# A change to a kernel

A Trainium2 kernel in Tile. Each change is traced through the code before it is run; then its result is given, and at the end why.

## The inputs

From the reference program:

~~~python
D_MODEL = 1024
BATCH = 1
SEQ = 256
DEPTH = 2
RWKV_HEADS = 8
RWKV_HEAD_DIM = 64
RWKV_WIDTH = RWKV_HEADS * RWKV_HEAD_DIM
DECAY_LORA = 64
AAA_LORA = 64
GATE_LORA = 128
RWKV_GN_EPS = 64e-5
RWKV_COLS = 3 * RWKV_WIDTH + DECAY_LORA + AAA_LORA + GATE_LORA
CONF_WIDTH = 256
CONF_CONV_WIDTH = 31
CONF_COLS = 2 * CONF_WIDTH
SHORT_WIDTH = 256
SHORT_CONV_WIDTH = 3
SHORT_COLS = 3 * SHORT_WIDTH
N_BRANCHES = 3
GATE_COLS = N_BRANCHES * D_MODEL
IN_COLS = RWKV_COLS + CONF_COLS + SHORT_COLS + GATE_COLS
D_FF = 2816
N_EXPERTS = 8
TOP_K = 2
EXPERT_FF = 2816
MOE_BLOCK = 256
LN_EPS = 1e-5
kernel_name = "hybrid_rwkv7_conformer_shortconv_moe_deepnorm"
~~~

The reference program's inputs, by name, type and shape:

~~~text
x: float32 [1, 256, 1024]
w_in: float32 [2, 1024, 6144]
rwkv_mu: float32 [2, 1792]
rwkv_w0: float32 [2, 512]
rwkv_w2: float32 [2, 64, 512]
rwkv_a0: float32 [2, 512]
rwkv_a2: float32 [2, 64, 512]
rwkv_g2: float32 [2, 128, 512]
rwkv_k_k: float32 [2, 512]
rwkv_k_a: float32 [2, 512]
rwkv_r_k: float32 [2, 8, 64]
rwkv_ln_g: float32 [2, 512]
rwkv_ln_b: float32 [2, 512]
rwkv_w_o: float32 [2, 512, 1024]
conf_dw: float32 [2, 31, 256]
conf_dw_b: float32 [2, 256]
conf_ln_g: float32 [2, 256]
conf_ln_b: float32 [2, 256]
conf_w_o: float32 [2, 256, 1024]
short_dw: float32 [2, 3, 256]
short_w_o: float32 [2, 256, 1024]
w_out: float32 [2, 1024, 1024]
ln1_g: float32 [2, 1024]
ln1_b: float32 [2, 1024]
ffn_w_gate: float32 [1, 1024, 2816]
ffn_w_up: float32 [1, 1024, 2816]
ffn_w_down: float32 [1, 2816, 1024]
moe_router: float32 [1, 1024, 8]
moe_w_gate: float32 [1, 8, 1024, 2816]
moe_w_up: float32 [1, 8, 1024, 2816]
moe_w_down: float32 [1, 8, 2816, 1024]
ln2_g: float32 [2, 1024]
ln2_b: float32 [2, 1024]
~~~

## The kernel

This version passes the check below. Parts that the changes do not touch are left out, as marked.

~~~python
import math
from contextlib import ExitStack
import numpy as np
import concourse.bass as bass
import concourse.bacc as bacc
import concourse.tile as tile
from concourse import mybir
from concourse.bass_utils import run_bass_kernel_spmd
F32 = mybir.dt.float32
F32R = mybir.dt.float32r
U32 = mybir.dt.uint32
I32 = mybir.dt.int32
# ... lines 13 to 15 left out
PSUM = bass.MemoryType.PSUM
D = 1024
T = 256
DEPTH = 2
NH = 8
CH = 4
FF = 2816
NE = 8
NJ = FF // 256
# ... lines 25 to 49 left out
NPAR = _n
def pack(inp):
# ... lines 52 to 54 left out
    def proj(w, pairs):
        for a, b in pairs:
            u = np.stack([w[:, c * 128:(c + 1) * 128].reshape(8, 128, 128) for c in (a, b)])
            units.append(u.transpose(2, 0, 1, 3).reshape(128, 2048))
    def outs(w, kt):
        n = 16 // kt
        u = w.reshape(kt, 128, 8 // n, n, 128).transpose(2, 1, 3, 0, 4)
        for g in range(8 // n):
            units.append(u[g].reshape(128, 2048))
    def rows(w):
        k = w.shape[0] // 256
        u = w.reshape(k, 2, 128, 1024).transpose(0, 2, 1, 3)
        for g in range(k):
            units.append(u[g].reshape(128, 2048))
    for l in range(DEPTH):
# ... lines 70 to 79 left out
        if l % 2 == 0:
# ... lines 81 to 84 left out
            for j in range(NJ):
                units.append(gu[2 * j].reshape(128, 2048))
                units.append(gu[2 * j + 1].reshape(128, 2048))
                units.append(dn[j].reshape(128, 2048))
        else:
            for e in range(NE):
# ... lines 91 to 94 left out
                for j in range(NJ):
                    units.append(gu[j, 0].reshape(128, 2048))
                    units.append(gu[j, 1].reshape(128, 2048))
                    units.append(dn[j].reshape(128, 2048))
# ... lines 99 to 101 left out
    par = np.empty((128, DEPTH, NPAR), np.float32)
    for l in range(DEPTH):
# ... lines 104 to 108 left out
        par[:, l, :] = np.concatenate(cols, axis=1)
    lora = np.stack([np.concatenate([np.concatenate([f["rwkv_w2"][l], f["rwkv_a2"][l]], axis=0),
# ... lines 111 to 113 left out
    arr = {
        "xtok": x.reshape(2, 128, D),
        "xT": x.T.reshape(8, 128, T).transpose(1, 0, 2),
        "wst": wst, "par": par, "lora": lora, "lnp": lnp, "router": router,
    }
    return {k: np.ascontiguousarray(v) for k, v in arr.items()}
class Net:
    A_TAGS = ("a", "Pi", "QR", "XV", "r", "k", "kk", "v", "RH")
    def __init__(self, ctx, tc, A, out, dbg=None, stop=None):
# ... lines 123 to 126 left out
        self.cst = ctx.enter_context(tc.tile_pool(name="cst", bufs=1))
        self.act = ctx.enter_context(tc.tile_pool(name="act", bufs=1))
        self.ring = ctx.enter_context(tc.tile_pool(name="ring", bufs=RING))
# ... lines 130 to 144 left out
    def fetch(self, src=None):
# ... lines 146 to 150 left out
        w = self.A["wst"][self.unit] if src is None else src
        if self.unit in CUT:
            for h in range(2):
                s = slice(h * 1024, (h + 1) * 1024)
# ... lines 155 to 159 left out
    def pick(self, pools, i):
        i %= sum(n for _, n in pools)
# ... lines 162 to 165 left out
    def split(self, src):
        pool = self.pick(self.hls, self.nhl)
        self.nhl += 1
        with ExitStack() as es:
# ... lines 170 to 173 left out
            self.nc.scalar.copy(hi, src)
            lo = pool.tile([128, 1024], F32R, name="lo")
            self.nc.vector.tensor_sub(lo, src, hi)
# ... lines 177 to 186 left out
    def after(self, n, ins):
        self.gates.append((self.nhl + n, ins))
# ... lines 189 to 194 left out
    def hilo(self, pool, src, shape, name, bufs=None):
        hi = pool.tile(shape, F32R, name=name + "h", bufs=bufs)
        lo = pool.tile(shape, F32R, name=name + "l", bufs=bufs)
        self.nc.scalar.copy(hi, src)
        self.nc.vector.tensor_sub(lo, src, hi)
        return hi, lo
    def constants(self):
        with self.tc.tile_pool(name="tmpc", bufs=1, side="right") as tp:
            self.constants_(tp)
    def constants_(self, tp):
# ... lines 205 to 207 left out
        self.ident = cst.tile([128, 128], F32, name="ident")
        nc.vector.tensor_scalar(self.ident, jp, 0.0, None, op0=OP.is_equal)
# ... lines 210 to 219 left out
        half = tp.tile([128, 1], F32, name="half")
        nc.vector.tensor_scalar(half, pf, 64.0, None, op0=OP.is_ge)
        sf = tp.tile([128, 1], F32, name="sf")
        self.stt(sf, half, -64.0, pf)
        mask = self.mc.tile([128, 128], F32, name="mask")
# ... lines 225 to 236 left out
        m1 = self.mc.tile([128, 64], F32, name="m1")
        m2 = self.mc.tile([128, 64], F32, name="m2")
        s2 = tp.tile([128, 1], F32, name="s2")
        t2 = tp.tile([128, 64], F32, name="t2")
        nc.vector.tensor_scalar(s2, sb, 2.0, None, op0=OP.is_ge)
        nc.vector.tensor_scalar(t2, tb, 2.0, None, op0=OP.is_ge)
        nc.vector.tensor_scalar(m2, t2, s2, None, op0=OP.is_gt)
        nc.vector.tensor_scalar(m1, tb, sb, None, op0=OP.is_gt)
        nc.vector.tensor_sub(m1, m1, m2)
        self.m1, self.m2 = m1, m2
        self.od = self.mc.tile([128, 1], F32, name="od")
        nc.vector.tensor_single_scalar(ci, si, 1, op=OP.bitwise_and)
        nc.vector.tensor_copy(self.od, ci)
        self.ev = self.mc.tile([128, 1], F32, name="ev")
        nc.vector.tensor_scalar(self.ev, self.od, -1.0, 1.0, op0=OP.mult, op1=OP.add)
        self.nev = self.mc.tile([128, 1], F32, name="nev")
        nc.vector.tensor_scalar(self.nev, self.ev, -1.0, None, op0=OP.mult)
        eyei = tp.tile([128, 256], I32, name="eyei")
        nc.gpsimd.iota(eyei, pattern=[[1, 16], [-1, 16]], base=0, channel_multiplier=0)
        self.eye = self.mc.tile([128, 16, 16], F32, name="eye")
        nc.vector.tensor_scalar(self.eye.rearrange("p a b -> p (a b)"), eyei, 0.0, None, op0=OP.is_equal)
        self.bd = self.mc.tile([128, 128], F32, name="bd")
        nc.vector.memset(self.bd, 0.0)
        nc.vector.memset(self.bd[0:64, 0:64], 1.0)
        nc.vector.memset(self.bd[64:128, 64:128], 1.0)
        self.bdm = self.mc.tile([128, 128], F32, name="bdm")
        nc.vector.tensor_scalar(self.bdm, self.bd, 1.0 / 64.0, None, op0=OP.mult)
        self.hs = self.mc.tile([128, 4, 8], F32, name="hs")
        nc.vector.memset(self.hs, 0.0)
        for i in range(4):
            for s in range(2):
                nc.vector.memset(self.hs[64 * s:64 * s + 64, i, 2 * i + s:2 * i + s + 1], 1.0)
        self.hsm = self.mc.tile([128, 4, 8], F32, name="hsm")
        nc.vector.tensor_scalar(self.hsm, self.hs, 1.0 / 64.0, None, op0=OP.mult)
        pt = self.pb()
        self.hsT = self.mc.tile([8, 4, 128], F32, name="hsT")
        for i in range(4):
            nc.tensor.transpose(pt[0:8, i * 128:(i + 1) * 128], self.hs[:, i, :], self.ident)
        nc.scalar.copy(self.hsT.rearrange("p a b -> p (a b)"), pt[0:8, :])
        self.onc = self.mc.tile([128, 128], F32, name="onc")
        nc.vector.memset(self.onc, 1.0 / 256.0)
        self.rst = self.mc.tile([128, 256], F32, name="rst")
        nc.vector.memset(self.rst, 1.0)
        nc.vector.memset(self.rst.rearrange("p (c t) -> p c t", t=64)[:, :, 0:1], 0.0)
        self.Sbd = [self.mc.tile([128, 4, 2, 64], F32, name=f"Sbd{i}") for i in range(2)]
        for t in self.Sbd:
            nc.vector.memset(t, 0.0)
        self.eps = cst.tile([128, 2], F32, name="eps")
        nc.vector.memset(self.eps[:, 0:1], LN_EPS)
        nc.vector.memset(self.eps[:, 1:2], GN_EPS)
    def params(self):
        nc = self.nc
        self.par = self.mc.tile([128, DEPTH, NPAR], F32, name="par")
        nc.gpsimd.dma_start(self.par, self.A["par"])
        self.omu = self.mc.tile([128, DEPTH, 18], F32, name="omu")
        nc.vector.tensor_scalar(self.omu[:, :, 0:14], self.par[:, :, 0:14], -1.0, 1.0, op0=OP.mult, op1=OP.add)
        ka = PAR["k_a"][0]
        nc.vector.tensor_scalar(self.omu[:, :, 14:18], self.par[:, :, ka:ka + 4], -1.0, 1.0, op0=OP.mult, op1=OP.add)
    def p(self, l, name, i):
        c = PAR[name][0] + i
        return self.par[:, l, c:c + 1]
    def start(self):
        nc, A = self.nc, self.A
        raw = self.ring.tile([128, 2048], F32, name="raw")
        w = A["wst"][0]
        self.unit = 1
        with self.tc.tile_pool(name="xin", bufs=1) as xp:
            xf = xp.tile([128, 8, T], F32, name="xf")
            nc.sync.dma_start(raw[:, 0:1024], w[:, 0:1024])
            for g in range(2):
                nc.sync.dma_start(xf[:, 4 * g:4 * g + 4], A["xT"][:, 4 * g:4 * g + 4])
            nc.sync.dma_start(raw[:, 1024:2048], w[:, 1024:2048])
            self.first = [self.split(raw[:, 0:1024])]
            self.xTh = self.act.tile([128, 8, T], F32R, name="xTh")
            self.xTl = self.act.tile([128, 8, T], F32R, name="xTl")
            for g in range(2):
                s = slice(4 * g, 4 * g + 4)
                nc.scalar.copy(self.xTh[:, s], xf[:, s])
                nc.vector.tensor_sub(self.xTl[:, s], xf[:, s], self.xTh[:, s])
            self.first.append(self.split(raw[:, 1024:2048]))
    def proj(self, region, hl):
        hi, lo = hl
        for k in range(8):
            s = slice(k * 128, (k + 1) * 128)
            self.mm3(region, hi[:, s], lo[:, s], self.xTh[:, k], self.xTl[:, k], k == 0, k == 7)
    def proj2(self):
        ps = self.pa()
        first, self.first = self.first, None
        for c, hl in enumerate(first or self.halves()):
            self.proj(ps[:, c * 256:(c + 1) * 256], hl)
        return ps
    def proj2_steps(self):
        ps = self.pa()
        for c, hl in enumerate(self.halves()):
            self.proj(ps[:, c * 256:(c + 1) * 256], hl)
            yield
        return ps
    def mixer(self, l):
        nc, tc = self.nc, self.tc
        other = self.fill(l)
        def step(n=1):
            for _ in range(n):
                next(other, None)
        W, WA_ = self.rwb, self.rw
        def t4(name, dt=F32, bufs=None):
            return (WA_ if name in self.A_TAGS else W).tile([128, 4, T], dt, name=name, bufs=bufs)
        dst = {"r": t4("r"), "k": t4("k"), "v": t4("v")}
        wa = W.tile([128, T], F32, name="Ls")
        pg = W.tile([128, T], F32, name="Tm")
        def shifted(ps, ct):
            t = W.tile([128, T], F32, name="sh", bufs=2)
            nc.gpsimd.memset(t[:, 0:1], 0.0)
            nc.scalar.activation(t[:, 1:T], ps[:, 0:T - 1], AF.Copy, scale=self.p(l, "mu", ct))
            o = wa if ct == WA else pg if ct == PG else dst["rkv"[ct // 4]][:, ct % 4, :]
            self.stt(o, ps, self.omu[:, l, ct:ct + 1], t)
        a = t4("a")
        P = W.tile([128, 16, 65], F32, name="P")
        Pi = t4("Pi")
        g = t4("g")
        def lora_part():
            nc.scalar.activation(wa[0:64], wa[0:64], AF.Tanh)
            nc.scalar.activation(pg, pg, AF.Sigmoid)
            sig = t4("tmp", bufs=2)
            cs = t4("tmp", bufs=2)
# ... lines 361 to 368 stand in the diff
                                         bias=self.p(l, "a0", i + j))
                    nc.scalar.activation(sig[:, i + j], pss[1][:, j * T:(j + 1) * T], AF.Sigmoid,
                                         bias=self.p(l, "w0", i + j))
                    nc.vector.tensor_tensor_scan(cs[:, i + j], self.rst, sig[:, i + j], 0.0, OP.mult, OP.add)
            for i in range(0, 4, 2):
                ps = self.pb()
                for j in range(2):
                    nc.tensor.matmul(ps[:, j * T:(j + 1) * T],
                                     lhsT=lora[:, 512 + (i + j) * 128:512 + (i + j + 1) * 128],
                                     rhs=pg, start=True, stop=True)
                nc.scalar.copy(g[:, i:i + 2].rearrange("p a t -> p (a t)"), ps)
            nc.gpsimd.memset(P[:, :, 0:1], 1.0)
            csv = cs.rearrange("p a (c t) -> p (a c) t", t=64)
            nc.scalar.activation(P[:, :, 1:65], csv, AF.Exp, scale=-EDEC)
            nc.scalar.activation(Pi, cs, AF.Exp, scale=EDEC)
        for pair in PROJ_A:
            ps = self.proj2()
            if pair[0] == WA:
                lora = self.ring.tile([128, 2048], F32, name="raw")[:, 0:1024]
                nc.sync.dma_start(lora, self.A["lora"][l])
                if l == 0:
                    self.params()
                    self.constants()
            for c, ct in enumerate(pair):
                shifted(ps[:, c * T:(c + 1) * T], ct)
            if pair[0] == WA:
                lora_part()
        r, k, v = dst["r"], dst["k"], dst["v"]
        self.dump(f"r{l}", r)
        self.dump(f"k{l}", k)
        self.dump(f"v{l}", v)
        self.dump(f"g{l}", g)
        kk = t4("kk")
        sq = t4("tmp", bufs=2)
        for i in range(4):
            nc.vector.tensor_scalar(kk[:, i], k[:, i], self.p(l, "k_k", i), None, op0=OP.mult)
            nc.scalar.activation(sq[:, i], k[:, i], AF.Square, scale=self.p(l, "k_k", i))
        ps = self.pb()
        for i in range(4):
            nc.tensor.matmul(ps[0:8, 0:T], lhsT=self.hs[:, i], rhs=sq[:, i], start=i == 0, stop=i == 3)
        d2 = W.tile([8, T], F32, name="d2")
# ... lines 410 to 416 stand in the diff
            t = W.tile([128, T], F32, name="sh", bufs=2)
            nc.vector.tensor_scalar(t, a[:, i], self.p(l, "k_a", i), self.omu[:, l, 14 + i:15 + i],
                                    op0=OP.mult, op1=OP.add)
            nc.vector.tensor_mul(k[:, i], k[:, i], t)
        nc.vector.tensor_mul(a, a, kk)
        nc.vector.tensor_mul(a, a, Pi)
        av = a.rearrange("p a (c t) -> p a c t", t=64)
        for i in range(0, 4, 2):
            ps = self.pb()
# ... lines 426 to 437 stand in the diff
        PC = W.tile([128, 4, CH], F32, name="PC")
        nc.vector.tensor_copy(PC, Pv[:, :, :, 64])
# ... lines 440 to 456 stand in the diff
                nc.tensor.matmul(ps[:, j * T:(j + 1) * T], lhsT=self.bd, rhs=rr[:, i + j], start=True, stop=True)
# ... lines 458 to 487 stand in the diff
        self.stt(Ls, y[:, :, 0:16], self.nev, y[:, :, 16:32], OP.mult, OP.subtract)
        Tm = W.tile([128, 16, 16], F32, name="Tm")
        nc.vector.tensor_copy(Tm, self.eye)
        tmp = W.tile([128, 256], F32, name="tmpT")
        for t in range(1, 16):
            tv = tmp[:, 0:t * t].rearrange("p (s j) -> p s j", s=t)
            nc.vector.tensor_mul(tv, Ls[:, t:t + 1, 0:t].to_broadcast([128, t, t]),
                                 Tm[:, 0:t, 0:t].rearrange("p j s -> p s j"))
            nc.vector.tensor_reduce(Tm[:, t, 0:t], tv, axis=AX.X, op=OP.add)
        TT = WA_.tile([128, 16, 64], F32, name="r")
        TN = WA_.tile([128, 16, 64], F32, name="k")
        nc.gpsimd.memset(TT, 0.0)
        nc.gpsimd.memset(TN, 0.0)
        for dstT, view in ((TT, "p t s -> p t s"), (TN, "p t s -> p s t")):
            E = WA_.tile([128, 16, 2, 16], F32, name="RH")
            src = Tm if dstT is TT else Tm.rearrange("p t s -> p s t")
            nc.vector.tensor_scalar(E[:, :, 0], src, self.ev, None, op0=OP.mult)
            nc.vector.tensor_scalar(E[:, :, 1], src, self.od, None, op0=OP.mult)
            for q in range(4):
                s = slice(32 * q, 32 * q + 32)
                o = dstT[s, :, 32 * (q % 2):32 * (q % 2) + 32].rearrange("p s (b t) -> p t s b", b=2)
                self.inv = nc.vector.transpose(o, E[s].rearrange("p t b s -> p t (b s)"))
        self.dump(f"TT{l}", TT)
        LT = []
# ... lines 512 to 518 stand in the diff
        def behind(n):
            with tc.issue_after(last[-1].ins):
                step(n)
        def sysmm(lhsT, rhs):
            out = []
            for b in range(2):
                ps = self.pb()
                for n in range(8):
                    for s in (slice(0, 64), slice(64, 128)):
                        ins = nc.tensor.matmul(ps[s, n * 64:(n + 1) * 64], lhsT=lhsT[s, 8 * b + n],
                                               rhs=rhs[s, 8 * b + n], start=True, stop=True)
                out.append(ps.rearrange("p (n t) -> p n t", n=8))
            last.append(ins)
            return out
        U = W.tile([128, 16, 64], F32, name="tmp", bufs=2)
        for b, ps in enumerate(sysmm(LT[0], TN)):
            nc.scalar.copy(U[:, 8 * b:8 * b + 8], ps)
        behind(STEPS[0])
        p1 = sysmm(TT, U)
        behind(STEPS[0])
        p2 = sysmm(U, TT)
        behind(STEPS[0])
        for b in range(2):
            s = slice(8 * b, 8 * b + 8)
            nc.vector.tensor_sub(TN[:, s], TN[:, s], p1[b])
            nc.vector.tensor_sub(TT[:, s], TT[:, s], p2[b])
        U = W.tile([128, 16, 64], F32, name="tmp", bufs=2)
        for b, ps in enumerate(sysmm(LT[1], TN)):
            nc.scalar.copy(U[:, 8 * b:8 * b + 8], ps)
        behind(STEPS[0])
        p2 = sysmm(U, TT)
        behind(STEPS[0])
        for b in range(2):
# ... lines 552 to 591 stand in the diff
                    else:
                        nc.vector.tensor_add(Sn[q, :, s], pv[q], S[q, :, s])
                        nc.vector.tensor_mul(Sn[q, :, s], Sn[q, :, s], pc)
# ... lines 595 to 608 stand in the diff
        self.dump(f"O{l}", O)
        fl = "p a t -> p (a t)"
        cen = t4("tmp", bufs=2)
        sq = t4("tmp", bufs=2)
        for i in range(0, 4, 2):
            ps = self.pb()
            for j in range(2):
                nc.tensor.matmul(ps[:, j * T:(j + 1) * T], lhsT=self.bdm, rhs=O[:, i + j], start=True, stop=True)
            nc.vector.tensor_sub(cen[:, i:i + 2].rearrange(fl), O[:, i:i + 2].rearrange(fl), ps)
            nc.scalar.activation(sq[:, i:i + 2], cen[:, i:i + 2], AF.Square)
        ps = self.pb()
        for i in range(4):
            nc.tensor.matmul(ps[0:8, 0:T], lhsT=self.hsm[:, i], rhs=sq[:, i], start=i == 0, stop=i == 3)
        rs = W.tile([8, T], F32, name="d2")
        nc.scalar.activation(rs, ps[0:8, 0:T], AF.Sqrt, bias=self.eps[0:8, 1:2])
        nc.vector.reciprocal(rs, rs)
        self.yah = t4("a", F32R)
        self.yal = t4("Pi", F32R)
        for i in range(0, 4, 2):
            s = slice(i, i + 2)
            ps = self.pb()
            for j in range(2):
                nc.tensor.matmul(ps[:, j * T:(j + 1) * T], lhsT=self.hsT[:, i + j], rhs=rs, start=True, stop=True)
            nc.vector.tensor_mul(cen[:, s].rearrange(fl), cen[:, s].rearrange(fl), ps)
            for j in range(i, i + 2):
                nc.vector.tensor_scalar(cen[:, j], cen[:, j], self.p(l, "ln_g", j), self.p(l, "ln_b", j),
                                        op0=OP.mult, op1=OP.add)
            nc.vector.tensor_add(cen[:, s], cen[:, s], bv[:, s])
            nc.vector.tensor_mul(cen[:, s], cen[:, s], g[:, s])
            nc.scalar.copy(self.yah[:, s], cen[:, s])
            nc.vector.tensor_sub(self.yal[:, s], cen[:, s], self.yah[:, s])
        self.dump(f"ya{l}", cen)
        self.x_old(l)
        step(1000)
    def x_old(self, l):
        self.xo = []
        for m, n in enumerate(("r", "k")):
            t = self.rw.tile([128, D], F32, name=n)
            self.nc.gpsimd.dma_start(t, (self.A["xtok"] if l == 0 else self.xsave)[m])
            self.xo.append(t)
    def fill(self, l):
# ... lines 650 to 652 left out
        with tc.tile_pool(name="fl", bufs=1) as W:
            u = W.tile([128, 2, T + 30], F32, name="u")
            nc.gpsimd.memset(u[:, :, 0:30], 0.0)
            for i, pair in enumerate(PROJ_B):
# ... lines 657 to 663 left out
            for i, pair in enumerate(PROJ_C):
                ps = yield from self.proj2_steps()
                if i < 2:
                    sg = W.tile([128, T], F32, name="sg", bufs=2)
                    nc.scalar.copy(sg, ps[:, 0:T])
# ... lines 669 to 707 left out
            for o, yh, yl in ((yc, self.ysh, self.ysl), (self.ybc, self.ych, self.ycl)):
                for hn, (hi, lo) in enumerate(self.halves()):
                    for n in range(0, 4, 2):
                        ps = self.pa()
                        for j in range(2):
                            for k in range(2):
                                s = slice(((n + j) * 2 + k) * 128, ((n + j) * 2 + k + 1) * 128)
# ... lines 715 to 717 left out
                        if o is self.ybc:
# ... lines 719 to 724 left out
    def merge(self, l):
        nc = self.nc
        mh = self.rw.tile([128, 8, T], F32R, name="QR")
        ml = self.rw.tile([128, 8, T], F32R, name="XV")
        for g in range(2):
            raw = self.fetch()
            for hn in range(2):
# ... lines 732 to 734 left out
                for j in range(2):
                    for k in range(4):
                        s = slice((j * 4 + k) * 128, (j * 4 + k + 1) * 128)
                        self.mm3(ps[:, j * T:(j + 1) * T], hi[:, s], lo[:, s], self.yah[:, k], self.yal[:, k],
                                 k == 0, k == 3)
                s = slice(n, n + 2)
                t = self.rw.tile([128, 2, T], F32, name="RH")
                nc.vector.tensor_mul(t, ps.rearrange("p (a t) -> p a t", a=2), self.ga[:, s])
                nc.vector.tensor_add(t, t, self.ybc[:, s])
                nc.scalar.copy(mh[:, s], t)
                nc.vector.tensor_sub(ml[:, s], t, mh[:, s])
        self.acc = [self.pb() for _ in range(4)]
# ... lines 747 to 754 left out
    def out_mm(self, lh, ll, hl, m, k, last, ns=(0, 1)):
        for n in ns:
            s = slice(n * 512, (n + 1) * 512)
# ... lines 758 to 765 left out
        row = self.A["lnp"][idx, j]
        self.nc.gpsimd.dma_start(t, bass.AP(tensor=row.tensor, offset=row.offset, ap=[[0, 128], [1, D]]))
    def norm(self, m, src, G, B, out=None):
        nc, cst = self.nc, self.cst
        x = self.xt[m]
        y = x if out is None else out
        st = cst.tile([128, 2, 6], F32, name="st", bufs=2)
        for n in range(2):
            s = slice(n * 512, (n + 1) * 512)
            if src is not None:
                self.stt(x[:, s], self.xo[m][:, s], ALPHA, src[n])
# ... lines 777 to 781 left out
        for n in range(2):
            s = slice(n * 512, (n + 1) * 512)
            self.stt(y[:, s], x[:, s], mv[:, 0:1], G[:, s], OP.subtract, OP.mult)
        nc.vector.reciprocal(rs, rs)
        for n in range(2):
            s = slice(n * 512, (n + 1) * 512)
            ins = self.stt(y[:, s], y[:, s], rs, B[:, s])
        return ins
    def to_T(self, m, dst=None):
        nc = self.nc
        if dst is None:
# ... lines 793 to 795 left out
            c = slice(m * 128, (m + 1) * 128)
            dst = self.xTh[:, :, c], self.xTl[:, :, c]
        ins = []
        for g in range(2):
            ps = self.pa()
            for j in range(4):
                k = 4 * g + j
                nc.tensor.transpose(ps[:, j * 128:(j + 1) * 128], self.xt[m][:, k * 128:(k + 1) * 128], self.ident)
            pv = ps.rearrange("p (a t) -> p a t", a=4)
            s = slice(4 * g, 4 * g + 4)
            if len(dst) == 1:
                ins.append((nc.scalar.copy, nc.vector.tensor_copy)[g](dst[0][:, s], pv))
                continue
            ins.append(nc.scalar.copy(dst[0][:, s], pv))
            nc.vector.tensor_sub(dst[1][:, s], pv, dst[0][:, s])
        return ins
    def ffn(self, l, W):
        nc = self.nc
        self.acc = None
        def down(m, j, hh, hl2, wd, ns=(0, 1)):
            for f in range(2):
                s = slice(m * 128, (m + 1) * 128)
                self.out_mm(hh[:, f, s], hl2[:, f, s], wd[f], m, 2 * j + f, 2 * NJ - 1, ns)
        todo = []
        for j in range(NJ):
            hh = W.tile([128, 2, T], F32R, name="hh", bufs=3)
            hl2 = W.tile([128, 2, T], F32R, name="hl2", bufs=3)
            for f in range(2):
# ... lines 824 to 827 left out
                nc.scalar.copy(hh[:, f], sg)
                nc.vector.tensor_sub(hl2[:, f], sg, hh[:, f])
            todo.append((j, hh, hl2, list(self.halves())))
            if self.acc is None:
                self.acc = [self.pb() for _ in range(4)]
# ... lines 833 to 841 left out
    def route_consts(self):
# ... lines 843 to 854 left out
        nc.vector.tensor_copy(self.identr, self.ident)
# ... lines 856 to 859 left out
        nc.vector.tensor_add(self.fold, self.ident[:, 0:64], self.ident[:, 64:128])
# ... lines 861 to 866 left out
        self.pos = C.tile([128, 2, NE], F32, name="pos")
# ... lines 868 to 873 left out
        ps = self.psr = self.pa()
# ... lines 875 to 878 left out
        nc, C, ps = self.nc, self.cst, self.psr
# ... lines 880 to 888 left out
    def places(self):
        nc = self.nc
        for m in range(2):
# ... lines 892 to 895 left out
            nc.vector.tensor_mul(self.pos[:, m], ps[:, 0:NE], self.sel[:, m])
    def weights(self, W):
        nc, C = self.nc, self.cst
        ps = self.pb()
# ... lines 900 to 916 left out
        self.dump("pos", self.pos)
        self.dump("wt", self.wt)
    def rank(self, cnt, W):
# ... lines 920 to 924 left out
        nc.vector.tensor_tensor(sq, key[:, None, :].to_broadcast([128, NE, NE]),
                                key[:, :, None].to_broadcast([128, NE, NE]), op=OP.is_gt)
# ... lines 927 to 929 left out
        nc.vector.tensor_tensor(self.perm, rk[:, None, :].to_broadcast([128, NE, NE]),
                                self.io8[:, :, None].to_broadcast([128, NE, NE]), op=OP.is_equal)
        nc.vector.tensor_mul(sq, self.perm, self.io8[:, None, :].to_broadcast([128, NE, NE]))
        of = C.tile([128, NE], F32, name="of")
        nc.vector.tensor_reduce(of, sq, axis=AX.X, op=OP.add)
        self.order = C.tile([128, NE], I32, name="order")
        nc.vector.tensor_copy(self.order, of)
        self.permute(self.posr, self.pos, W)
# ... lines 938 to 947 left out
    def permute(self, out, src, W):
        nc = self.nc
        t = W.tile([128, 256], F32, name="fs", bufs=2)[:, 0:128].rearrange("p (m a b) -> p m a b", m=2, a=NE)
        for m in range(2):
            nc.vector.tensor_mul(t[:, m], self.perm, src[:, m, None, :].to_broadcast([128, NE, NE]))
        nc.vector.tensor_reduce(out, t, axis=AX.X, op=OP.add)
    def one_hots(self, big, small, W):
# ... lines 955 to 957 left out
        for m in range(2):
            if big is not None:
                pos = self.posr if big else self.pos
                ins.append(nc.vector.tensor_scalar(oh[:, m, 0:128], self.slot, pos[:, m, big:big + 1], None,
                                                   op0=OP.is_equal))
            if small is not None:
                ins.append(nc.vector.tensor_scalar(oh[:, m, 128:256], self.slot2, self.posr[:, m, small:small + 1],
                                                   None, op0=OP.is_equal))
        return oh, ins
    def gather(self, oh, big, small, W):
# ... lines 968 to 973 left out
        if small:
            xs = W.tile([128, 8, 128], F32R, name="xes", bufs=2)
        def mms(kp, pool):
            ps = pool()
            for kk in range(2):
                s = slice((2 * kp + kk) * 128, (2 * kp + kk + 1) * 128)
# ... lines 980 to 984 left out
        def parts(pv, kp):
            q = slice(2 * kp, 2 * kp + 2)
            if big:
                yield xh[:, q], xl[:, q], pv[:, :, 0:128]
            if small:
                yield xs[:, q, 0:64], xs[:, q, 64:128], pv[:, :, w - 64:w]
        def highs(pv, kp):
            for hi, _, src in parts(pv, kp):
                nc.scalar.copy(hi, src)
        def lows(pv, kp):
            return [nc.vector.tensor_sub(lo, src, hi) for hi, lo, src in parts(pv, kp)]
        return ((xh, xl) if big else None), (xs if small else None), mms, highs, lows
    def expert_unit(self, r, j, c):
# ... lines 998 to 1003 left out
        src = self.A["wst"][bass.ds(self.who[r] * (3 * NJ) + (self.base + 3 * j + c), 1)]
        return src.rearrange("a p c -> p (a c)")
    def moe(self, W):
        nc, tc = self.nc, self.tc
        acc = self.macc
        u, n = self.unit, sum(n for _, n in self.rings)
# ... lines 1010 to 1015 left out
        steps = [streams[0].pop(0) for _ in range(2)]
        while streams[0] or streams[1]:
            for st in (streams[1], streams[0]):
                if st:
                    steps.append(st.pop(0))
# ... lines 1021 to 1027 left out
        def at(lag, fn):
            nonlocal seq
            seq += 1
            later.append((now + lag, seq, fn))
# ... lines 1032 to 1039 left out
        def turn(r, lag):
            oh, c = ohs[r]
            def mm():
# ... lines 1043 to 1045 left out
                def cp():
                    oht[r] = W.tile([128, T], F32R, name="oht", bufs=4)
                    nc.scalar.copy(oht[r], ps[:, 0:T])
                at(4, cp)
            at(lag, mm)
        def coming(big, small, lag, gap):
            def go():
                oh, _ = self.one_hots(big, small, W)
                xb, xs, mms, highs, lows = self.gather(oh, big is not None, small is not None, W)
                if big is not None:
                    xe[big], ohs[big] = xb, (oh, 0)
                if small is not None:
                    xe[small], ohs[small] = xs, (oh, 128)
                for kp in range(4):
                    def pe(kp=kp):
                        pv = mms(kp, self.pb)
                        at(4, lambda: highs(pv, kp))
                        at(4, lambda: lows(pv, kp))
                    at(1 + gap * kp, pe)
                for i, r in enumerate((big, small)):
                    if r is not None:
                        turn(r, 4 * gap + 2 + 2 * i)
            at(lag, go)
        def hidden_big(r, j, ps):
# ... lines 1070 to 1072 left out
            def turned():
                pt = self.pa()
                for f in range(2):
                    nc.tensor.transpose(pt[:, f * 128:(f + 1) * 128], sg[:, f * 128:(f + 1) * 128], self.ident)
                pv = pt[:, 0:256].rearrange("p (a t) -> p a t", a=2)
                def split():
                    hh = W.tile([128, 2, 128], F32R, name="hh", bufs=2)
                    hl = W.tile([128, 2, 128], F32R, name="hl2", bufs=2)
                    nc.scalar.copy(hh, pv)
                    nc.vector.tensor_sub(hl, pv, hh)
                    hid[r, j] = hh, hl
                at(3, split)
            at(1, turned)
        def hidden_small(r, j, ps):
            gu = W.tile([128, 512], F32, name="gu")
            nc.scalar.copy(gu, ps)
# ... lines 1089 to 1092 left out
            pv = pt[:, 0:256].rearrange("p (a t) -> p a t", a=4)
            def act():
                sg = W.tile([128, 2, 64], F32, name="fs", bufs=2)
                nc.scalar.activation(sg, pv[:, 0:2], AF.Silu)
                nc.vector.tensor_mul(sg, sg, pv[:, 2:4])
                def split():
                    hh = W.tile([128, 2, 128], F32R, name="hh", bufs=2)
                    nc.scalar.copy(hh[:, :, 0:64], sg)
                    nc.vector.tensor_sub(hh[:, :, 64:128], sg, hh[:, :, 0:64])
                    hid[r, j] = (hh,)
                at(2, split)
            at(3, act)
        def scatter(r, quick=False):
            y = Y.pop(r)
            d = 0 if quick else 1
            def half(n):
                s = slice(n * 512, (n + 1) * 512)
                yh = W.tile([128, 512], F32R, name="yh", bufs=2)
                yl = W.tile([128, 512], F32R, name="yl", bufs=2)
                nc.scalar.copy(yh, y[n])
                nc.vector.tensor_sub(yl, y[n], yh)
                def mm(m):
# ... lines 1115 to 1117 left out
                    at(d, lambda: self.stt(acc[:, m, s], ps, self.wtr[:, m, r:r + 1], acc[:, m, s]))
                for m in range(2):
                    at(d * (1 + 2 * m), lambda m=m: mm(m))
            at(4 * d, lambda: half(0))
            at(6 * d, lambda: half(1))
        def product(kind, rj, i, hl):
# ... lines 1124 to 1126 left out
            if kind == 0:
# ... lines 1128 to 1130 left out
                for kk in range(2):
                    k, s = 2 * i + kk, slice(kk * 512, (kk + 1) * 512)
# ... lines 1133 to 1136 left out
                if i == 3:
                    del gps[rj]
                    at(4, lambda: (hidden_big if big else hidden_small)(r, j, ps))
            else:
# ... lines 1141 to 1146 left out
                for n in range(2):
                    s = slice(n * 512, (n + 1) * 512)
# ... lines 1149 to 1159 left out
        xe[0], _, mms, highs, lows = self.gather(oh, True, False, W)
        ohs[0] = oh, 0
        for kp in range(4):
            pv = mms(kp, self.pa)
            highs(pv, kp)
            ins += lows(pv, kp)
        self.after(SPLITS[1], ins[SPLITS[4]])
        with tc.manual_schedule(engines={E.PE, E.DVE, E.Activation, E.SP}):
            raw = None
            for now, (kind, rj, i) in enumerate(halves):
# ... lines 1170 to 1174 left out
                if now == 0:
                    at(1, lambda: self.weights(W))
                    for m in range(2):
                        at(3, lambda m=m: nc.scalar.mul(acc[:, m], self.xt[m], ALPHA))
# ... lines 1179 to 1188 left out
    def spill(self, W, base, after):
# ... lines 1190 to 1192 left out
        pos = K.tile([128, 2, NE], F32, name="spos")
# ... lines 1194 to 1196 left out
        both = self.ring.tile([128, 2048], F32, name="raw")
# ... lines 1198 to 1203 left out
        ps, pt = self.pa(), self.pb()
        pr = self.psA.tile([128, 512], F32R, name="pa")
        with tc.If(most > 0):
            for m in range(2):
                nc.vector.tensor_sub(pos[:, m], self.pos[:, m], self.cap)
            nc.vector.tensor_copy(wt, self.wt)
            with tc.For_i(0, NE, 1) as e:
                nc.vector.memset(ya, 0.0)
                for m in range(2):
                    nc.vector.tensor_scalar(oh[:, m], self.slot, pos[:, m, 0:1], None, op0=OP.is_equal)
                for k in range(8):
                    for m in range(2):
                        s = slice(k * 128, (k + 1) * 128)
                        nc.tensor.matmul(ps[:, 0:128], lhsT=self.xkh[:, m, s], rhs=oh[:, m], start=m == 0, stop=False)
                        nc.tensor.matmul(ps[:, 0:128], lhsT=self.xkl[:, m, s], rhs=oh[:, m], start=False, stop=m == 1)
                    nc.scalar.copy(xe[:, k], ps[:, 0:128])
                for m in range(2):
                    nc.tensor.transpose(pr[:, m * 128:(m + 1) * 128], oh[:, m], self.identr)
                nc.scalar.copy(oht, pr[:, 0:T])
                for j in range(NJ):
                    for u in range(12):
                        src = wst[bass.ds(e * (3 * NJ) + (base + 3 * j + u // 4), 1)]
                        w = raw[u % 4]
                        nc.sync.dma_start(w, src[:, :, u % 4 * 512:(u % 4 + 1) * 512].rearrange("a p c -> p (a c)"))
# ... lines 1228 to 1231 left out
                    for f in range(2):
                        nc.tensor.transpose(pt[:, f * 128:(f + 1) * 128], sg[:, f * 128:(f + 1) * 128], self.ident)
                    nc.scalar.copy(h.rearrange("p f t -> p (f t)"), pt[:, 0:256])
# ... lines 1235 to 1238 left out
                for m in range(2):
                    for n in range(2):
                        s = slice(n * 512, (n + 1) * 512)
                        nc.tensor.matmul(pt, lhsT=oht[:, m * 128:(m + 1) * 128], rhs=ya[:, s], start=True, stop=True)
                        self.stt(self.macc[:, m, s], pt, wt[:, m, 0:1], self.macc[:, m, s])
                for t in (pos, wt):
# ... lines 1245 to 1247 left out
    def run(self):
        nc, tc = self.nc, self.tc
        self.mixc = ExitStack()
        self.mc = self.mixc.enter_context(tc.tile_pool(name="mixc", bufs=1))
# ... lines 1252 to 1254 left out
        for l in range(DEPTH):
            moe = l % 2
            rw = ExitStack()
            self.rw = W = rw.enter_context(tc.tile_pool(name=f"rw{l}", bufs=1, side="right", reuse_waits="tile"))
            with tc.tile_pool(name=f"rwb{l}", bufs=1, reuse_waits="tile") as self.rwb:
# ... lines 1260 to 1263 left out
            with tc.tile_pool(name=f"ring{l}", bufs=RING2, reuse_waits="tile") as R, \
                    tc.tile_pool(name=f"hl{l}", bufs=HL2, reuse_waits="tile") as H:
                self.rings.append((R, RING2))
                self.hls.append((H, HL2))
# ... lines 1268 to 1277 left out
                for m in range(2):
                    ins = self.norm(m, [self.acc[2 * m], self.acc[2 * m + 1]], G, B)
                    if moe:
                        xT.append(W.tile([128, 8, 128], F32, name=("a", "r")[m]))
# ... lines 1282 to 1289 left out
                        nc.scalar.copy(kh[:, m], self.xt[m])
# ... lines 1291 to 1303 left out
                with tc.tile_pool(name=f"ffn{l}", bufs=1, side="right", reuse_waits="tile") as W:
                    if not moe:
                        G, B = self.ln_rows(2 * l + 1, W)
                        self.ffn(l, W)
                        src = [[self.acc[2 * m], self.acc[2 * m + 1]] for m in range(2)]
                        for m in range(2):
                            ins = self.norm(m, src[m], G, B)
                            self.hold(m, ins, self.to_T(m), SPLITS[3])
                            nc.gpsimd.dma_start(self.xsave[m], self.xt[m])
                    else:
# ... lines 1314 to 1321 left out
                        def close():
                            for m in range(2):
                                self.norm(m, None, gb[:, 0], gb[:, 1], fin[:, m])
                                for n, q in enumerate((nc.sync, nc.scalar)):
                                    s = slice(n * 512, (n + 1) * 512)
# ... lines 1327 to 1332 left out
def kernel(**inputs):
# ... lines 1334 to 1336 left out
    for k, v in arrays.items():
        feed[f"in_{k}"] = v
        A[k] = nc.dram_tensor(f"in_{k}", v.shape, mybir.dt.from_np(v.dtype), kind="ExternalInput").ap()
# ... lines 1340 to 1345 left out
~~~

## The check

Each version is built for the chip and then run in the instruction-level simulator with its race detector on. The run must end, and the outputs must be finite and agree with the reference within bounds. A version can fail by a data race, a semaphore race, a deadlock, NaN or inf, wrong values, a read of memory that it has not written, or a refusal by the build. The simulator fills memory that was never written with NaN and refuses most reads of bytes that still belong to an earlier tile. Tile gives a tile its slot at its first write; tiles of one tag take their slots in the order in which the code first writes them, while other ready work may be reordered; a deadlock over slots is found when the kernel is built.

## Change 1, to the kernel above

~~~diff
--- before.py
+++ after.py
@@ -361,8 +361,10 @@
             for i in range(0, 4, 2):
                 pss = self.pb(), self.pb()
                 for j in range(2):
-                    for ps, q in zip(pss, (slice(64, 128), slice(0, 64))):
-                        nc.tensor.matmul(ps[:, j * T:(j + 1) * T], lhsT=lora[q, (i + j) * 128:(i + j + 1) * 128],
+                    for n, s in ((0, 1), (1, 0), (0, 0), (1, 1)):
+                        q = slice(64 - 64 * n, 128 - 64 * n)
+                        col = (i + j) * 128 + 64 * s
+                        nc.tensor.matmul(pss[n][64 * s:64 * s + 64, j * T:(j + 1) * T], lhsT=lora[q, col:col + 64],
                                          rhs=wa[q], start=True, stop=True)
                 for j in range(2):
                     nc.scalar.activation(a[:, i + j], pss[0][:, j * T:(j + 1) * T], AF.Sigmoid,
@@ -410,7 +412,7 @@
         nc.vector.tensor_scalar(d2, ps[0:8, 0:T], 1e-24, None, op0=OP.max)
         nc.vector.reciprocal(d2, d2)
         QR = WA_.tile([128, 4, CH, 2, 64], F32, name="QR")
-        BK = [W.tile([128, 4, 2, 64], F32, name="BK", bufs=5) for _ in range(CH)]
+        BK = [W.tile([128, CH, 2, 64], F32, name="BK", bufs=5) for _ in range(4)]
         c4 = "p a (c t) -> p a c t"
         Pv = P.rearrange("p (a c) t -> p a c t", c=CH)
         for i in range(4):
@@ -426,12 +428,12 @@
             for j in range(2):
                 nc.tensor.matmul(ps[:, j * T:(j + 1) * T], lhsT=self.hsT[:, i + j], rhs=d2, start=True, stop=True)
             psv = ps.rearrange("p (a c t) -> p a c t", a=2, c=CH)
-            for c in range(CH):
-                nc.vector.tensor_mul(BK[c][:, i:i + 2, 1 - c % 2], av[:, i:i + 2, c], psv[:, :, c])
+            for j in range(2):
+                nc.vector.tensor_mul(BK[i + j][:, :, 1 - j], av[:, i + j], psv[:, j])
         kv = k.rearrange("p a (c t) -> p a c t", t=64)
         Piv = Pi.rearrange("p a (c t) -> p a c t", t=64)
-        for c in range(CH):
-            nc.vector.tensor_mul(BK[c][:, :, c % 2], kv[:, :, c], Piv[:, :, c])
+        for i in range(4):
+            nc.vector.tensor_mul(BK[i][:, :, i % 2], kv[:, i], Piv[:, i])
         for i in range(4):
             nc.vector.tensor_mul(QR[:, i, :, 0], kk.rearrange(c4, t=64)[:, i], Pv[:, i, :, 0:64])
             nc.vector.tensor_mul(QR[:, i, :, 1], r.rearrange(c4, t=64)[:, i], Pv[:, i, :, 1:65])
@@ -440,17 +442,21 @@
         rr = t4("tmp", bufs=2)
         for i in range(4):
             self.stt(rr[:, i], r[:, i], self.p(l, "r_k", i), k[:, i], OP.mult, OP.mult)
-        XV = WA_.tile([128, CH, NH, 64], F32, name="XV")
-        for c in range(CH):
-            e = c % 2
-            nc.gpsimd.memset(XV[64 - 64 * e:128 - 64 * e, c], 0.0)
+        XV = WA_.tile([128, CH, 2, 4, 64], F32, name="XV")
+        vf = v.rearrange("p a t -> p (a t)")
         for cp in range(2):
             ps = self.pb()
-            for i in range(4):
-                nc.tensor.transpose(ps[:, i * 128:(i + 1) * 128], v[:, i, cp * 128:(cp + 1) * 128], self.ident)
+            for i in (1, 3, 0, 2):
+                for b in range(2):
+                    pos, col = i * T + (2 * cp + b) * 64, b * 256 + i // 2 * 128
+                    if i % 2:
+                        nc.tensor.transpose(ps[:, col:col + 128], vf[:, pos - 64:pos + 64], self.ident)
+                    else:
+                        nc.tensor.transpose(ps[0:64, col:col + 128], vf[:, pos:pos + 64], self.ident)
             for e in range(2):
-                s = slice(64 * e, 64 * e + 64)
-                nc.scalar.copy(XV[s, 2 * cp + e].rearrange("p h t -> p (h t)"), ps[s])
+                q = slice(64 * e, 64 * e + 64)
+                nc.scalar.copy(XV[q, 2 * cp:2 * cp + 2, e].rearrange("p c h t -> p c (h t)"),
+                               ps[q].rearrange("p (c x) -> p c x", c=2))
         for i in range(0, 4, 2):
             ps = self.pb()
             for j in range(2):
@@ -458,30 +464,31 @@
             nc.vector.tensor_mul(v[:, i:i + 2].rearrange("p a t -> p (a t)"), ps,
                                  v[:, i:i + 2].rearrange("p a t -> p (a t)"))
         bv = v
-        M = W.tile([128, 2, 2, NH, 128], F32, name="M")
-        for c in range(CH):
+        M = W.tile([128, 2, 16, 128], F32, name="M")
+        for i in range(4):
             pss = [self.pb() for _ in range(2)]
-            for i in range(4):
-                for hb, ps in enumerate(pss):
+            for c in range(CH):
+                for hb, b in ((0, 0), (1, 1), (0, 1), (1, 0)):
                     q = slice(64 * hb, 64 * hb + 64)
-                    nc.tensor.matmul(ps[:, i * 128:(i + 1) * 128], lhsT=BK[c][q, i].rearrange("p s t -> p (s t)"),
+                    nc.tensor.matmul(pss[hb][64 * b:64 * b + 64, c * 128:(c + 1) * 128], lhsT=BK[i][q, c, b],
                                      rhs=QR[q, i, c].rearrange("p s t -> p (s t)"), start=True, stop=True)
             for hb, ps in enumerate(pss):
-                nc.vector.tensor_mul(M[:, c % 2, c // 2, 4 * hb:4 * hb + 4], ps.rearrange("p (a t) -> p a t", a=4),
+                n = hb * 8 + i // 2 * 4
+                nc.vector.tensor_mul(M[:, i % 2, n:n + 4], ps.rearrange("p (a t) -> p a t", a=4),
                                      self.mask[:, None, :].to_broadcast([128, 4, 128]))
         BKt = []
-        for c in range(CH):
+        for i in range(4):
             ps = self.pb()
-            for i in range(4):
-                nc.tensor.transpose(ps[:, i * 128:(i + 1) * 128], BK[c][:, i].rearrange("p s t -> p (s t)"), self.ident)
-            BKt.append(W.tile([128, NH, 64], F32, name="BK", bufs=5))
-            nc.scalar.copy(BKt[c].rearrange("p h t -> p (h t)"), ps)
+            for c in range(CH):
+                nc.tensor.transpose(ps[:, c * 128:(c + 1) * 128], BK[i][:, c].rearrange("p s t -> p (s t)"), self.ident)
+            BKt.append(W.tile([128, CH, 2, 64], F32, name="BK", bufs=5))
+            nc.scalar.copy(BKt[i].rearrange("p c s t -> p (c s t)"), ps)
         self.dump(f"M{l}", M)
         step(STEPS[3])
         y = WA_.tile([128, 16, 32], F32, name="kk")
         for q in range(4):
             par = 1 if q < 2 else 0
-            src = M[32 * q:32 * q + 32, par].rearrange("p c h t -> p (c h) t")
+            src = M[32 * q:32 * q + 32, par]
             src = src[:, :, 32 * (q % 2):32 * (q % 2) + 32].rearrange("p s (b t) -> p t s b", b=2)
             nc.vector.transpose(y[32 * q:32 * q + 32], src)
         Ls = W.tile([128, 16, 16], F32, name="Ls")
@@ -512,7 +519,7 @@
         for n, m in (("a", self.m1), ("Pi", self.m2)):
             Lt = WA_.tile([128, 16, 64], F32, name=n)
             for s, par in ((slice(0, 64), 1), (slice(64, 128), 0)):
-                nc.gpsimd.tensor_mul(Lt[s], M[s, par, :, :, 0:64].rearrange("p c h t -> p (c h) t"),
+                nc.gpsimd.tensor_mul(Lt[s], M[s, par, :, 0:64],
                                      m[s, None, :].to_broadcast([64, 16, 64]))
             LT.append(Lt)
         last = []
@@ -552,40 +559,47 @@
             s = slice(8 * b, 8 * b + 8)
             nc.vector.tensor_sub(TT[:, s], TT[:, s], p2[b])
         self.dump(f"GT{l}", TT)
+        def at(x, c):
+            return x % 2 * 8 + x // 2 * 4 + c
         O = t4("P")
         S = None
+        half = slice(0, 64), slice(64, 128)
         for c in range(CH):
-            cp, e = divmod(c, 2)
-            xs = slice(64 - 64 * e, 128 - 64 * e)
             ps = self.pb()
-            for h in range(NH):
-                i, s = divmod(h, 2)
-                nc.tensor.matmul(ps[xs, h * 64:(h + 1) * 64], lhsT=M[:, e, cp, 4 * s + i, 0:64], rhs=XV[:, c, h],
-                                 start=h == 0, stop=c == 0 and h == 7, skip_group_check=True)
+            for x in range(4):
+                for e in range(2):
+                    nc.tensor.matmul(ps[half[1 - e], x * 64:(x + 1) * 64], lhsT=M[half[e], e, at(x, c), 0:64],
+                                     rhs=XV[half[e], c, e, x], start=x == 0, stop=c == 0 and x == 3,
+                                     skip_group_check=True)
             if c:
                 for i in range(4):
-                    nc.tensor.matmul(ps[xs, i * 128:(i + 1) * 128], lhsT=QR[:, i, c, 0],
-                                     rhs=S[:, i].rearrange("p s t -> p (s t)"), start=False, stop=i == 3,
+                    e = i % 2
+                    nc.tensor.matmul(ps[half[1 - e], i // 2 * 128:i // 2 * 128 + 128], lhsT=QR[:, i, c, 0],
+                                     rhs=S[:, i].rearrange("p s t -> p (s t)"), start=False, stop=i > 1,
                                      skip_group_check=True)
-            RH = WA_.tile([128, NH, 64], F32, name="RH")
-            nc.scalar.mul(RH[xs].rearrange("p h t -> p (h t)"), ps[xs], -1.0)
+            RH = WA_.tile([128, 4, 64], F32, name="RH")
+            nc.scalar.mul(RH.rearrange("p h t -> p (h t)"), ps[:, 0:256], -1.0)
             ps = self.pb()
-            for h in range(NH):
-                n = cp * NH + 4 * (h % 2) + h // 2
-                nc.tensor.matmul(ps[xs, h * 64:(h + 1) * 64], lhsT=TT[xs, n], rhs=RH[xs, h], start=True, stop=True)
-            nc.scalar.copy(XV[xs, c].rearrange("p h t -> p (h t)"), ps[xs])
+            for x in range(4):
+                for e in range(2):
+                    q = half[1 - e]
+                    nc.tensor.matmul(ps[q, x * 64:(x + 1) * 64], lhsT=TT[q, at(x, c)], rhs=RH[q, x],
+                                     start=True, stop=True)
+            for e in range(2):
+                q = half[1 - e]
+                nc.scalar.copy(XV[q, c, e].rearrange("p h t -> p (h t)"), ps[q, 0:256])
             step(STEPS[1])
             Sn = None
             if c + 1 < CH:
                 ps = self.pb()
-                for h in range(NH):
-                    i, s = divmod(h, 2)
-                    nc.tensor.matmul(ps[64 * s:64 * s + 64, i * 64:(i + 1) * 64], lhsT=BKt[c][:, h], rhs=XV[:, c, h],
-                                     start=True, stop=True)
+                for i in range(4):
+                    for s in range(2):
+                        nc.tensor.matmul(ps[half[s], i * 64:(i + 1) * 64], lhsT=BKt[i][:, c, s],
+                                         rhs=XV[:, c, i % 2, i // 2 * 2 + s], start=True, stop=True)
                 Sn = self.Sbd[c % 2]
                 pv = ps[:, 0:256].rearrange("p (a t) -> p a t", a=4)
                 for s in range(2):
-                    q = slice(64 * s, 64 * s + 64)
+                    q = half[s]
                     pc = PC[q, :, c:c + 1].to_broadcast([64, 4, 64])
                     if S is None:
                         nc.vector.tensor_mul(Sn[q, :, s], pv[q], pc)
@@ -595,14 +609,15 @@
             ps = self.pb()
             for i in range(4):
                 for s in range(2):
-                    h = 2 * i + s
-                    nc.tensor.matmul(ps[64 * s:64 * s + 64, i * 64:(i + 1) * 64], lhsT=XV[:, c, h],
-                                     rhs=M[:, e, cp, 4 * s + i, 64:128], start=i == 0, stop=c == 0 and i == 3,
+                    x = i // 2 * 2 + s
+                    nc.tensor.matmul(ps[half[s], i * 64:(i + 1) * 64], lhsT=XV[:, c, i % 2, x],
+                                     rhs=M[:, i % 2, at(x, c), 64:128], start=i == 0, stop=c == 0 and i == 3,
                                      skip_group_check=True)
             if c:
                 for i in range(4):
-                    nc.tensor.matmul(ps[:, i * 64:(i + 1) * 64], lhsT=S[:, i].rearrange("p s t -> p (s t)"),
-                                     rhs=QR[:, i, c, 1], start=False, stop=i == 3, skip_group_check=True)
+                    for s in range(2):
+                        nc.tensor.matmul(ps[half[s], i * 64:(i + 1) * 64], lhsT=S[half[s], i, s],
+                                         rhs=QR[half[s], i, c, 1], start=False, stop=i == 3, skip_group_check=True)
             nc.scalar.copy(O[:, :, c * 64:(c + 1) * 64], ps[:, 0:256].rearrange("p (a t) -> p a t", a=4))
             S = Sn
             step(STEPS[2])
~~~

### Trace

1. Hunks in order.
- LoRA matmuls: four 64×64 tiles per j into `pss[n]`.
- `BK`: indexed by i, shape [128,4,2,64], tag "BK", bufs 5.
- `BK` writes: slot `1 - j` and slot `i % 2`.
- `XV`: shape [128,4,2,4,64], memset removed, new transposes and copies.
- `M`: shape [128,2,16,128], 64-column matmuls; `BKt` per i.
- `y` and `Lt` reads lose a rearrange.
- Recurrence: `at(x, c)`, `RH` [128,4,64], new operands and start/stop flags.
- `O` matmuls: the S term splits per half.
No explicit semaphore is touched. `M` stays 4096 elements per partition, `XV` 2048 and `BK` 512; `RH` shrinks. Lines defining `pb` are left out.

2. LoRA. n=0 gives q=64:128 and n=1 gives q=0:64, as before. For i+j=0 the tiles are (0,1) col 64 → `pss[0][64:128]`, (1,0) col 0 → `pss[1][0:64]`, then the two remaining halves. For i+j=3, col is 384 or 448, ending at 512. Do two row tiles share a bank? `pss[0]` only sees rows 64:128 and `pss[1]` only rows 0:64. All 128 partitions are written before the Sigmoid reads.

3. `BK`. `BK[i + j][:, :, 1 - j]` with i in {0,2} has j equal to the parity e of the index, so the a-term sits in slot 1−e. `BK[i][:, :, i % 2]` puts k in slot e. Shapes are [128,4,64] on all three operands, with one PSUM input. First writes run 0,1,2,3 and take four slots. `BKt[0]` takes the fifth. `BKt[1]` needs `BK[0]` released; its last readers are the i=0 transposes, traced earlier. `BKt[3]` needs `BK[2]`, likewise. No cycle forms.

4. V transposes. cp=0, i=1, b=0: pos=256, input 192:320, col 0. Partitions 64:128 receive v[1] chunk 0; partitions 0:64 receive v[0] chunk 3 as filler, which is written data. Then i=0, b=0 writes `ps[0:64, 0:128]` with v[0] chunk 0 over the filler. Middle: i=3, b=1, col 384, overwritten below by i=2, b=1, col 384. Last: cp=1, i=3, b=1: pos=960, input 896:1024, inside 1024. Could the filler land last? The Trainium skill, "PSUM — Partial Sum Buffer", states that matmuls start and complete in program order, and a transpose is a matmul; the order `(1, 3, 0, 2)` puts the filler first. The output [64,128] matches input [128,64] and the 128 identity. Nothing accumulates in this bank. The copy gives `XV[half e, c, e, x]` = v with x = i//2·2+s, since column = b·256 + (i//2)·128 + s·64.

5. Removed memset. It zeroed the half of `XV` that the old K=128 matmul read before it was written. Who now reads `XV[half[1-e], c, e]` first? The first matmul reads `rhs=XV[half[e], c, e, x]`, only the v half. The other half is written by `nc.scalar.copy(XV[q, c, e]..., ps[q, 0:256])` with q=half[1−e], for both e, before the full reads `XV[:, c, i % 2, ...]` in the state and O matmuls of the same c. The memset also carried the tile's first write, which passes to the scalar copy of the transposed v. No unwritten byte is read.

6. `M`. `pss[hb]` receives only row tile hb; b picks output partitions, so slot b lands on half b: k rows on half e, a rows on half 1−e. This is the old arrangement with i's parity in place of c's, and one `mask` served both parities. Index n = hb·8 + (i//2)·4 + c. Against `at`: x%2 = s = hb and x//2 = i//2. Example i=3, hb=1, c=2: n=14; x=3 gives 8+4+2=14. Parity 0 (i=0,2) and parity 1 (i=1,3) each fill 0:16.

7. `y` and `Lt`. Partitions 0:64 take par 1, where slot 0 is the a-term; partitions 64:128 take par 0, slot 1, also the a-term. `TT[half[1-e], n]` therefore belongs to parity e, system n, which is what `TT[q, at(x, c)]` with q=half[1−e] reads.

8. First accumulation. x=0, e=0 starts on partitions 64:128; x=0, e=1 starts on 0:64. The skill page named in step 4 says a start clears the bits of the bank only on the quadrants written, so neither clears the other. x=1..3 find clear bits and overwrite columns 64:256. For c≥1, i=0 adds at half 1, columns 0:128 (x=0,1 of e=0); i=1 at half 0, 0:128; i=2 at half 1, 128:256; i=3 at half 0, 128:256. All those bits are set, so they add. `stop=i > 1` closes each half. The dropped contraction rows multiplied zeros before, so values are unchanged. `RH` reads `ps[:, 0:256]`, fully written.

9. Row tiles in that bank. The same page names a collision for writes from different row tiles of one tiling mode into one bank × quadrant. In the x loop, rows 0:64 write quadrants 2–3 and rows 64:128 write quadrants 0–1: disjoint quadrants. The `QR` matmuls then write the same quadrants with K=128. These span all array rows, including those of the K=64 tile, and are a different tile size, so they are not a second row tile of the same mode. They follow in program order. The `TT` matmuls use row q and output q, again disjoint quadrants.

10. State. Transposing `BK[i][:, c]` gives partitions (slot, t) and columns (s, d), so `BKt[i][:, c, s]` has k on half e and a on half 1−e, matching v and the solved term in `XV[:, c, e, x]`. For i=3, s=1: e=1, x=3, output `ps[64:128, 192:256]`. Every matmul is start and stop. `Sn[q, :, s]` writes diagonal blocks only; off-diagonal blocks keep the memset zero, which the K=128 read in step 8 needs.

11. `O`. `start=i == 0` fires once per half. i=1..3 overwrite their columns. For c≥1, `lhsT=S[half[s], i, s]` with `rhs=QR[half[s], i, c, 1]` adds the diagonal block's product into half s, equal to the old block-diagonal product. Both operands start on the same partition. Row tile s writes only half s, after K=128 writes to that half: the mix of step 9 in reverse order, closed on the same grounds. For c=3, S is `Sbd[0]` from c=2, and columns 192:256 of `O` are filled.

12. Weighing. Indices, parities, written-bits and slot counts agree on every trip run. No fault is certain. The possible one is a bank conflict from K=64 and K=128 matmuls accumulating into the same quadrants (steps 9 and 11); each quadrant sees a single 64-row tile, fixed by `ps[half[1 - e], ...]` and `ps[half[s], ...]`. The riskiest new access is the full read of `XV[:, c, i % 2, x]` without the memset, closed by `nc.scalar.copy(XV[q, c, e]..., ps[q, 0:256])`. The version is expected to pass.

Verdict before the run: it passes the check (chance of passing: 75 in 100).

### Result

The version passed the check. It also gave the right result on a Trainium2 chip.

## Why change 1 passed

A near version failed with a data race:

~~~text
PsumBankConflict: PSUM bank conflict (core 0): PE WRITE(pb_1903) and the earlier PE WRITE(pb_1903) both use PSUM bank 6, partitions 0-31, and nothing orders them: the earlier instruction is PE instruction #1196 and engine PE is only synchronized with PE instructions through #1156. PSUM collision: two Tensor Engine matmuls from different row tiles (stationary operands at SBUF partitions 64 and 0, tiling mode 64x64) write the same PSUM bank quadrant (partitions 0-63 and 0-63) without ordering. The PE array runs different row tiles of one tiling mode concurrently; on trn2 this is NRT error 1004 (PSUM_COLLISION) at 4 or more fp32 columns per matmul and silently wrong sums at 1-2 columns.
[cut]
~~~

From that version to this one (the hunks that bear on the fault; 2 others are left out):

~~~diff
--- before.py
+++ after.py
@@ -279,5 +279,7 @@
         nc.vector.memset(self.rst, 1.0)
         nc.vector.memset(self.rst.rearrange("p (c t) -> p c t", t=64)[:, :, 0:1], 0.0)
-        self.Sbd = [self.mc.tile([128, 4, 64], F32, name=f"Sbd{i}") for i in range(2)]
+        self.Sbd = [self.mc.tile([128, 4, 2, 64], F32, name=f"Sbd{i}") for i in range(2)]
+        for t in self.Sbd:
+            nc.vector.memset(t, 0.0)
         self.eps = cst.tile([128, 2], F32, name="eps")
         nc.vector.memset(self.eps[:, 0:1], LN_EPS)
@@ -571,9 +573,9 @@
                                      skip_group_check=True)
             if c:
-                for a2 in range(2):
-                    for e, hb in ((1, 0), (0, 1), (0, 0), (1, 1)):
-                        i, x = 2 * a2 + e, 2 * a2 + hb
-                        nc.tensor.matmul(ps[half[1 - e], x * 64:(x + 1) * 64], lhsT=QR[half[hb], i, c, 0],
-                                         rhs=S[half[hb], i], start=False, stop=a2 == 1 and hb == e, skip_group_check=True)
+                for i in range(4):
+                    e = i % 2
+                    nc.tensor.matmul(ps[half[1 - e], i // 2 * 128:i // 2 * 128 + 128], lhsT=QR[:, i, c, 0],
+                                     rhs=S[:, i].rearrange("p s t -> p (s t)"), start=False, stop=i > 1,
+                                     skip_group_check=True)
             RH = WA_.tile([128, 4, 64], F32, name="RH")
             nc.scalar.mul(RH.rearrange("p h t -> p (h t)"), ps[:, 0:256], -1.0)
@@ -597,10 +599,12 @@
                 Sn = self.Sbd[c % 2]
                 pv = ps[:, 0:256].rearrange("p (a t) -> p a t", a=4)
-                pc = PC[:, :, c:c + 1].to_broadcast([128, 4, 64])
-                if S is None:
-                    nc.vector.tensor_mul(Sn, pv, pc)
-                else:
-                    nc.vector.tensor_add(Sn, pv, S)
-                    nc.vector.tensor_mul(Sn, Sn, pc)
+                for s in range(2):
+                    q = half[s]
+                    pc = PC[q, :, c:c + 1].to_broadcast([64, 4, 64])
+                    if S is None:
+                        nc.vector.tensor_mul(Sn[q, :, s], pv[q], pc)
+                    else:
+                        nc.vector.tensor_add(Sn[q, :, s], pv[q], S[q, :, s])
+                        nc.vector.tensor_mul(Sn[q, :, s], Sn[q, :, s], pc)
             ps = self.pb()
             for i in range(4):
~~~

The weakest place was the state term added into the recurrence's first bank, `ps[half[1 - e], ...]`. The Trainium skill, "PSUM — Partial Sum Buffer", and the message state the same rule: two matmuls from different row tiles of one tiling mode must not write one bank quadrant unordered.

The near version split this term into 64×64 tiles, `lhsT=QR[half[hb], i, c, 0]` writing `ps[half[1 - e], x * 64:(x + 1) * 64]`. With e=1 the output is partitions 0-63. The x loop and (e,hb)=(1,1) write it from rows at partition 64, and (1,0) writes it from rows at partition 0. That matches the message's partitions 64 and 0 and outputs 0-63. The pair is likely the x loop's last matmul and the (1,0) matmul.

This version uses `lhsT=QR[:, i, c, 0]` over all 128 rows, with `rhs=S[:, i]` block-diagonal. The zero off-diagonal blocks come from `nc.vector.memset(t, 0.0)` on `Sbd`, and `Sn[q, :, s]` writes only the diagonal blocks. Each half then sees a single 64-row tile, `M[half[e], ...]` into `half[1 - e]`. In the `O` bank, `S[half[s], i, s]` writes only `ps[half[s], ...]`. The message limits the collision to one tiling mode, and the 128-row matmul has a different tile size. The chip run gave the right result.

The trace in hindsight. Step 9 decided it: each quadrant gets one 64-row tile, and the `QR` matmuls use all 128 rows. Step 10 supplied the zero off-diagonal blocks of `Sbd`. Step 7 took the layout of `TT` from the parity of `M` without tracing the transposes. Step 6 took the shared `mask` from the printed `self.mask[:, None, :]` line that both versions keep; the values of `mask` and the lines of `pb` are left out. The pass settles the doubt in steps 9 and 11 about mixing 64-row and 128-row matmuls in one quadrant, and the chip run gave correct values with that mix.

To carry over. When a 128-row matmul is split into 64-row tiles, list for each PSUM bank and quadrant the starting partitions of the `lhsT` operands that write it. Two different 64-row starts of one tiling mode into one bank quadrant, with nothing ordering them, collide.
